# A change to a kernel

A Trainium2 kernel in Tile for eight cores. Each change is traced through the code before it is run; then its result is given, and at the end why.

## The inputs

From the reference program:

~~~python
D_MODEL = 1024
BATCH = 1
SEQ = 1024
DEPTH = 2
GRID_W = 64
CTX_LEN = 256
N_HEADS = 8
N_KV_HEADS = 2
HEAD_DIM = 64
GROUP = N_HEADS // N_KV_HEADS
ATTN_W = N_HEADS * HEAD_DIM
KV_W = N_KV_HEADS * HEAD_DIM
SHORT_W = 512
SHORT_K = 3
CONF_W = 512
CONF_K = 31
N_BRANCH = 3
Q_BLOCK = 128
ROPE_THETA = 10000.0
RMS_EPS = 1e-6
LN_EPS = 1e-5
SPLIT_SIZES = (ATTN_W, KV_W, KV_W, ATTN_W,
               SHORT_W, SHORT_W, SHORT_W, SHORT_W,
               CONF_W, CONF_W, CONF_W,
               N_BRANCH * D_MODEL)
D_IN = sum(SPLIT_SIZES)
K_LO = ATTN_W
V_HI = ATTN_W + 2 * KV_W
kernel_name = "hybrid_gqa_shortconv_conformer_dit_block"
_drawn_inputs = setup_float32
def setup_float32(seed: int = 0) -> dict:
    key = jax.random.key(0)
    ks = jax.random.split(key, 24)
    f32 = jnp.float32
    beta = (8.0 * DEPTH) ** -0.25
    def nrm(k, shape, scale):
        return jax.random.normal(k, shape, f32) * scale
    return {
        "x": nrm(ks[0], (BATCH, SEQ, D_MODEL), 1.0),
        "c": nrm(ks[1], (BATCH, D_MODEL), 1.0),
        "ctx": nrm(ks[2], (BATCH, CTX_LEN, D_MODEL), 1.0),
        "c_ctx": nrm(ks[3], (D_MODEL,), 1.0),
        "w_mod": nrm(ks[4], (DEPTH, D_MODEL, 3 * D_MODEL), D_MODEL ** -0.5),
        "b_mod": nrm(ks[5], (DEPTH, 3 * D_MODEL), 0.02),
        "w_in": nrm(ks[6], (DEPTH, D_MODEL, D_IN), D_MODEL ** -0.5),
        "q_gain": 1.0 + nrm(ks[7], (DEPTH, HEAD_DIM), 0.02),
        "k_gain": 1.0 + nrm(ks[8], (DEPTH, HEAD_DIM), 0.02),
        "w_proj_attn": nrm(ks[9], (DEPTH, ATTN_W, D_MODEL), beta * ATTN_W ** -0.5),
        "w_short_conv": nrm(ks[10], (DEPTH, SHORT_K, SHORT_W), SHORT_K ** -0.5),
        "w_proj_short": nrm(ks[11], (DEPTH, SHORT_W, D_MODEL), beta * SHORT_W ** -0.5),
        "w_conf_dw": nrm(ks[12], (DEPTH, CONF_K, CONF_W), CONF_K ** -0.5),
        "b_conf_dw": nrm(ks[13], (DEPTH, CONF_W), 0.02),
        "conf_ln_g": 1.0 + nrm(ks[14], (DEPTH, CONF_W), 0.02),
        "conf_ln_b": nrm(ks[15], (DEPTH, CONF_W), 0.02),
        "w_proj_conf": nrm(ks[16], (DEPTH, CONF_W, D_MODEL), beta * CONF_W ** -0.5),
        "b_proj_conf": nrm(ks[17], (DEPTH, D_MODEL), 0.02),
        "w_out": nrm(ks[18], (DEPTH, D_MODEL, D_MODEL), beta * D_MODEL ** -0.5),
        "post_ln_g": 1.0 + nrm(ks[19], (DEPTH, D_MODEL), 0.02),
        "post_ln_b": nrm(ks[20], (DEPTH, D_MODEL), 0.02),
    }
def setup_float32(seed=0):
    import zlib
    import numpy as np
    out = dict(_drawn_inputs(seed))
    spreads = {}
    factors = {'ctx': 8.0,
     'c_ctx': 6.027,
     'b_mod': 6.147,
     'q_gain': 8.0,
     'k_gain': 8.0,
     'b_conf_dw': 8.0,
     'conf_ln_g': 58.661,
     'conf_ln_b': 53.441,
     'b_proj_conf': 35.364}
    for name, (base, spread) in spreads.items():
        noise = np.random.default_rng([zlib.crc32(name.encode()), seed]).standard_normal(out[name].shape)
        drawn = base * np.exp(spread * noise) if base else spread * noise
        out[name] = __import__('jax').numpy.asarray(drawn.astype(out[name].dtype))
    for name, factor in factors.items():
        out[name] = (out[name] * factor).astype(out[name].dtype)
    return out
def setup_inputs():
    return {k: jnp.asarray(v).astype(jnp.bfloat16) for k, v in setup_float32(0).items()}
~~~

## The kernel

This version passes the check below. Parts that the changes do not touch are left out, as marked.

~~~python
import numpy as np
import ml_dtypes
import concourse.bass as bass
from concourse import mybir
from concourse.replica_groups import get_dma_mask_from_physical, logical_to_physical_core_id
from concourse.libnrt import PhysicalAddress
BF = mybir.dt.bfloat16
F32 = mybir.dt.float32
I32 = mybir.dt.int32
AF = mybir.ActivationFunctionType
OP = mybir.AluOpType
AX = mybir.AxisListType
GROUPS = [list(range(8))]
ALPHA = (2.0 * 2) ** 0.25
O_Q, O_KV, O_ZA, O_SB, O_SC, O_SH, O_ZS, O_CA, O_CG, O_ZC, O_G = (
    0, 512, 768, 1280, 1792, 2304, 2816, 3328, 3840, 4352, 4864)
KA, KVV, KC, KVC, KL, KW = 0, 256, 386, 450, 482, 546
def input_shard_spec():
    r = ("core_a", "core_b", "hbm")
    return {
        "x": (None, r, None),
        "ctx": (None, r, None),
        "w_mod": (None, None, r),
        "b_mod": (None, r),
    }
C_ID, C_PERM, C_1, C_MK, C_BLK, C_M32, C_N = 0, 128, 256, 259, 263, 265, 297
def _consts():
    p = np.arange(128)
# ... lines 29 to 31 left out
    for i in range(3):
        c[:, C_1 + i] = 1.0 / (512 << i)
    for i in range(4):
        c[i, C_MK + i] = -1.0
        c[64 + i, C_MK + i] = -1.0
    c[p, C_BLK + p // 64] = 0.5 / 64
    c[p, C_M32 + p % 32] = 1.0
    return c.astype(ml_dtypes.bfloat16)
def _rope():
    n = np.arange(1024)
    fr = 10000.0 ** (-np.arange(16) / 16.0)
    tab = np.zeros((8, 128, 256), np.float32)
    for f in range(128):
        d = f % 64
        pos = (n // 64) if d < 32 else (n % 64)
        ang = pos * fr[d % 16]
        sgn = -1.0 if (d % 32) < 16 else 1.0
        tab[:, f, 0:128] = np.cos(ang).reshape(8, 128)
        tab[:, f, 128:256] = (sgn * np.sin(ang)).reshape(8, 128)
    return tab
def kernel(tc, ins, outs):
    nc = tc.nc
    V, S, G, PE = nc.vector, nc.scalar, nc.gpsimd, nc.tensor
# ... lines 55 to 61 left out
    with st:
        P1 = st.enter_context(tc.sbuf_pool(name="persist", bufs=1))
        W2 = st.enter_context(tc.sbuf_pool(name="work2", bufs=2))
        WP = st.enter_context(tc.sbuf_pool(name="weights", bufs=1))
        PP = st.enter_context(tc.psum_pool(name="pproj", bufs=3))
        PS = st.enter_context(tc.psum_pool(name="patt", bufs=3))
        PO = st.enter_context(tc.psum_pool(name="pacc", bufs=2))
        RING = 12 * 8192
        ring = [0, 0]
        def wtile(shape):
            n = 2 * int(np.prod(shape[1:]))
            off = ring[1] if ring[1] + n <= RING else 0
            ring[0] += 1
            ring[1] = off + n
            i = ring[0]
            return WP.tile(shape, BF, name=f"w{i}", tag=f"w{i}", offset=off)
        chain = []
        mods = []
        def wdma(out_, in_, depth=3):
            h = out_.shape[1] // 2
            for a in (0, h):
                d = nc.sync.dma_start(out=out_[:, a:a + h], in_=in_[:, a:a + h])
                if len(chain) == 5:
                    tc.add_manual_dep(d.ins, mods[0].ins.name, mybir.DependencyInfo(mybir.DependencyClass.Sync, mybir.DependencyReason.DATA), reason="modulation first")
                if len(chain) >= depth:
                    tc.add_manual_dep(d.ins, chain[-depth].ins.name, mybir.DependencyInfo(mybir.DependencyClass.Sync, mybir.DependencyReason.DATA), reason="queue depth")
                chain.append(d)
        def pproj(dt=F32, n=512):
            return PP.tile([128, n], dt, name="pp", tag="pp")
        st.enter_context(tc.manual_schedule(engines={mybir.EngineType.PE}))
        c_rows = P1.tile([16, 128], BF, name="c_rows")
        b_rows = P1.tile([6, 128], BF, name="b_rows")
        nc.sync.dma_start(out=c_rows[0:8, :], in_=ins["c"][0].rearrange("(k p) -> k p", p=128))
        cst = P1.tile([128, C_N], BF, name="cst")
# ... lines 96 to 98 left out
        x_nat = P1.tile([128, 1024], BF, name="x_nat", tag="tA")
        ctx_nat = P1.tile([32, 1024], BF, name="ctx_nat", tag="tB")
# ... lines 101 to 106 left out
        prm = P1.tile([100, 128], BF, name="prm")
        row = 0
        R = {}
# ... lines 110 to 113 left out
        rope = P1.tile([128, 256], F32, name="rope")
        dwr = []
        for l in range(2):
            t = P1.tile([128, 128], BF, name=f"dwr{l}")
            V.memset(t[:], 0.0)
            dwr.append(t)
        def load_params_a():
            nc.sync.dma_start(out=rope[:], in_=rope_d[bass.ds(pid_s, 1)].squeeze(0))
        def load_params_b():
            row = 4
            for nm, n in (("w_short_conv", 24), ("b_conf_dw", 8), ("conf_ln_g", 8), ("conf_ln_b", 8),
                          ("b_proj_conf", 16), ("post_ln_g", 16), ("post_ln_b", 16)):
                src = ins[nm]
                src = src.rearrange("l k (c p) -> (l k c) p", p=128) if nm == "w_short_conv" else \
                    src.rearrange("l (c p) -> (l c) p", p=128)
                G.dma_start(out=prm[row:row + n, :], in_=src)
                R[nm] = row
                row += n
        def load_dwr(l):
            w = ins["w_conf_dw"][l]
            for j in range(4):
                nm_ = 8 if j < 3 else 7
                nc.sync.dma_start(out=dwr[l][0:16 * nm_, 32 * j:32 * j + 32],
                                  in_=w[bass.ds(j, nm_, 4), :].rearrange("m (a i) -> m a i", i=32))
        def wchunk_cols(l, col, n):
            t = wtile([128, 8, n])
            wdma(t[:, :, 0:n], ins["w_in"][l].rearrange("(k p) n -> p k n", p=128)[:, :, col:col + n])
            return t
        pc = pproj(BF, 1024)
        pw0 = PS.tile([128, 512], F32, name="pw", tag="ps")
        def heat0(n):
            for _ in range(n):
                PE.matmul(pw0[:, 0:256], ident, cst[:, 0:256], start=True, stop=True, skip_group_check=True)
        heat0(5)
        PE.transpose(pc[:, 0:16], c_rows[0:16, :], ident[0:16, 0:16])
        cth = P1.tile([128, 16], F32, name="cth")
        S.activation(cth[:], pc[:, 0:16], AF.Tanh, scale=0.5)
        csi0 = P1.tile([128, 16], F32, name="csi0")
        V.scalar_tensor_tensor(csi0[:], cth[:], 1.0, pc[:, 0:16], OP.add, OP.mult)
        csk = P1.tile([128, 8, 4], BF, name="csk")
# ... lines 154 to 157 left out
        bmT = P1.tile([128, 6], F32, name="bmT")
        modc = [P1.tile([128, 24, 2], F32, name=f"modc{l}") for l in range(2)]
        def mod_layer(l, wm):
# ... lines 161 to 169 left out
            snd = P1.tile([128, 3, 2], F32, name=f"mod_tx{l}")
# ... lines 171 to 173 left out
            with tc.collective(replica_groups=GROUPS, shared_outs=[dst], sems=1, stream="mod") as cc:
                (rs,) = cc.sems
                inc = cc.remote_dma_broadcast_einops(dst, snd[:].rearrange("p c v -> p (c v)"), remote_sem=rs, repeat="R p c -> S p R c")
                cc.wait_inc(rs, inc, acquire=[dst])
        def mod_cols(l):
            V.tensor_scalar(modc[l][:, 8:16, :], modc[l][:, 8:16, :], 1.0, None, OP.add)
            V.tensor_scalar(modc[l][:, 16:24, :], modc[l][:, 16:24, :], 0.5, None, OP.mult)
# ... lines 181 to 183 left out
        xT = P1.tile([128, 8, 160], BF, name="xT", tag="xT")
        axT = P1.tile([128, 8, 160], BF, name="axT")
# ... lines 186 to 198 left out
        prT = P1.tile([128, 100], F32, name="prT")
        shT = P1.tile([128, 24], BF, name="shT")
        hcb = P1.tile([128, 8], F32, name="hcb")
        hcg = P1.tile([128, 8], F32, name="hcg")
        def params_a():
            pd = pproj(BF, 1024)
            PE.transpose(pd[:, 0:4], prm[0:4, :], ident[0:4, 0:4])
            V.tensor_copy(prT[:, 0:4], pd[:, 0:4])
        def params_b():
            pd = pproj(BF, 1024)
            PE.transpose(pd[:, 0:100], prm[:], ident[0:100, 0:100])
            V.tensor_copy(prT[:, 4:100], pd[:, 4:100])
            a = R["w_short_conv"]
            V.tensor_scalar(shT[:], pd[:, a:a + 24], 0.5, None, OP.mult)
            V.tensor_scalar(hcb[:], prT[:, R["conf_ln_b"]:R["conf_ln_b"] + 8], 0.5, None, OP.mult)
            V.tensor_scalar(hcg[:], prT[:, R["conf_ln_g"]:R["conf_ln_g"] + 8], 0.5, None, OP.mult)
        params_a()
        mkf = P1.tile([128, 4], F32, name="mkf")
        V.tensor_copy(mkf[:], cst[:, C_MK:C_MK + 4])
        permf = P1.tile([128, 128], F32, name="permf")
        V.tensor_copy(permf[:], perm)
        qa = [P1.tile([128, 4, 160], BF, name=f"qa{g}") for g in range(2)]
        kvs = P1.tile([128, KW], BF, name="kvs")
        kvrx = P1.tile([128, 8, KW], BF, name="kvrx")
        vc = P1.tile([128, 2, 130], BF, name="vc")
# ... lines 224 to 232 left out
        hrx = P1.tile([128, 10, 256], BF, name="hrx")
        V.memset(hrx[:, 0, :], 0.0)
        V.memset(hrx[:, 9, :], 0.0)
        hs = P1.tile([128, 4, 64], BF, name="hs")
        V.memset(hs[:], 0.0)
        hp = P1.tile([128, 4, 224], BF, name="hp")
        V.memset(hp[:], 0.0)
        sp = P1.tile([128, 4, 164], BF, name="sp")
        load_params_b()
        def pcol(nm, l, i=0, n=None):
            nn = {"b_proj_conf": 8, "post_ln_g": 8, "post_ln_b": 8, "q_gain": 1, "k_gain": 1}.get(nm, 4)
            c0 = R[nm] + l * nn + i
            return prT[:, c0:c0 + (n or 1)]
        u = P1.tile([128, 8, 160], BF, name="u")
        ulo = P1.tile([128, 8, 32], BF, name="ulo")
        ah1 = P1.tile([128, 8, 128], BF, name="ah1")
        def warm(n, rhs, lhsT=None):
            pw = PS.tile([128, 512], F32, name="pw", tag="ps")
            w = int(np.prod(rhs.shape[1:]))
            o = pw[:, 0:w] if len(rhs.shape) == 2 else pw[:, 0:w].rearrange("p (a b) -> p a b", a=rhs.shape[1])
            for _ in range(n):
                PE.matmul(o, ident if lhsT is None else lhsT, rhs, start=True, stop=True, skip_group_check=True)
        def rsqrt(h, n, dsts, between=lambda: None):
            y = W2.tile([128, n], F32, name="nw_y", tag=f"nwy{n}")
            t = W2.tile([128, n], F32, name="nw_t", tag=f"nwt{n}")
            V.tensor_scalar(y[:].bitcast(I32), h.bitcast(I32), -0.5, float(0x5F3759DF - (1 << 22)), OP.mult, OP.add)
            between()
            for it in range(2):
                if n <= 2:
                    for c in range(n):
                        V.scalar_tensor_tensor(t[:, c:c + 1], y[:, c:c + 1], y[:, c:c + 1], h[:, c:c + 1], OP.mult, OP.mult)
                else:
                    V.tensor_tensor(t[:], y[:], y[:], OP.mult)
                    V.tensor_tensor(t[:], t[:], h, OP.mult)
                between()
                if it == 0:
                    V.scalar_tensor_tensor(y[:], t[:], 1.5, y[:], OP.subtract, OP.mult)
                else:
                    for d_ in dsts:
                        V.scalar_tensor_tensor(d_, t[:], 1.5, y[:], OP.subtract, OP.mult)
        def ln_cols(zt, zq, nk, ones, cx, heat=None):
            n = 2 if cx else 1
            nt = 160 if cx else 128
            pst = pproj()
            if heat:
                warm(heat[0], zq[:, 2:4, :])
            for a, src, on in ((0, zt, ones[0]), (n, zq, ones[1])):
                for c in range(n):
                    for k in range(nk):
                        PE.matmul(pst[:, a + c:a + c + 1], src[:, k, 32 * c:32 * c + 128], on, start=(k == 0), stop=(k == nk - 1))
            if heat:
                warm(heat[1], zq[:, 6:8, :])
            mn = W2.tile([128, n], F32, name="lnm", tag=f"lnm{n}")
            V.tensor_copy(mn[:], pst[:, 0:n])
            x = W2.tile([128, n], F32, name="lnx", tag=f"lnx{n}")
            V.scalar_tensor_tensor(x[:], mn[:], 0.5, mn[:], OP.mult, OP.mult)
            V.scalar_tensor_tensor(x[:], pst[:, n:2 * n], 0.5e-5, x[:], OP.add, OP.subtract)
            yb = W2.tile([128, 2, n], BF, name="lnyb", tag=f"lnyb{n}")
            rsqrt(x[:], n, [yb[:, 0, :]])
            V.tensor_tensor(yb[:, 1, :], mn[:], yb[:, 0, :], OP.mult)
            if heat:
                ab = ln_bcast(yb, n, nt)
                warm(heat[2], zq[:, 4:6, :], yb[:, 0, 0:1].to_broadcast([128, 128]))
                return lambda: ab
            return lambda: ln_bcast(yb, n, nt)
        def ln_bcast(yb, n, nt):
            pb = pproj()
            for i in range(2):
                for c in range(n):
                    PE.matmul(pb[:, nt * i + 128 * c:nt * i + 128 * c + (32 if c else 128)], yb[:, i, c:c + 1].to_broadcast([128, 128]),
                              ident[:, 96:128] if c else ident, start=True, stop=True)
            ab = W2.tile([128, 2, 160], BF, name="lnab", tag="lnab")
            S.activation(ab[:, :, 0:nt], pb[:, 0:2 * nt].rearrange("p (i n) -> p i n", n=nt), AF.Copy)
            return ab
        def make_D(l):
            pd = pproj(BF, 1024)
            PE.transpose(pd[:, 0:128], dwr[l][:], ident)
            wd = P1.tile([128, 128], BF, name="wd", tag="wd")
            V.tensor_scalar(wd[:], pd[:, 0:128], 0.5, None, OP.mult)
            D = P1.tile([128, 128, 32], BF, name="D", tag="D")
            mk = cst[:, C_M32:C_M32 + 32].unsqueeze(1)
            for i in range(4):
                G.tensor_tensor(D[:, 32 * i:32 * i + 32, :], wd[:, 32 * i:32 * i + 32].unsqueeze(2).to_broadcast([128, 32, 32]),
                                mk.to_broadcast([128, 32, 32]), OP.mult)
            return D
        def make_sg(l):
            sg = P1.tile([128, 12, 128], BF, name="sg", tag="sg")
            src = shT[:, 12 * l:12 * l + 12]
            G.affine_select(out=sg[:], in_=src.unsqueeze(2).to_broadcast([128, 12, 128]),
                            pattern=[[0, 12], [-1, 128]], compare_op=OP.is_equal, fill=0.0, base=0, channel_multiplier=1)
            return sg
        heat0(8)
        mod_cols(0)
        uc32 = P1.tile([128, 8, 32], F32, name="uc32")
# ... lines 327 to 336 left out
        def layer(l):
# ... lines 338 to 345 left out
            def mm(ps, w, n):
                for k in range(8):
                    PE.matmul(ps, w(k), u[:, k, 0:n], start=(k == 0), stop=(k == 7))
            def proj(w, cols, n):
                ps = pproj()
                v = ps[:, 0:len(cols) * n].rearrange("p (c n) -> p c n", n=n)
                for i, c in enumerate(cols):
                    mm(v[:, i, :], (lambda k: w[:, k, 128 * c:128 * c + 128]), n)
                return v
            def norm_stat(pv, n, cx):
                nn = 160 if cx else 128
                sq = W2.tile([128, 4, 160], BF, name="sq", tag="sq", bufs=1)
                S.activation(sq[:, 0:n, 0:nn], pv, AF.Square)
                nc_ = 4 * n if cx else 2 * n
                pss = PO.tile([128, 512], F32, name="pss", tag="po")
                for j in range(n):
                    PE.matmul(pss[:, 2 * j:2 * j + 2], sq[:, j, 0:128], blk2, start=True, stop=True)
                    if cx:
                        PE.matmul(pss[:, 2 * n + 2 * j:2 * n + 2 * j + 2], sq[:, j, 32:160], blk2, start=True, stop=True)
                x = W2.tile([128, 16], F32, name="ssx", tag="ssxc")
                V.tensor_scalar(x[:, 0:nc_], pss[:, 0:nc_], 0.5e-6, None, OP.add)
                y = W2.tile([128, 16], F32, name="ssy", tag="ssy")
                yhl = W2.tile([128, 2, 16], BF, name="yhl", tag="yhl")
                rsqrt(x[:, 0:nc_], nc_, [yhl[:, 0, 0:nc_], y[:, 0:nc_]])
                V.tensor_tensor(yhl[:, 1, 0:nc_], y[:, 0:nc_], yhl[:, 0, 0:nc_], OP.subtract)
                return yhl
            def norm_rope(pv, n, j0, ntot, yhl, cx, gain, sink):
                nn = 160 if cx else 128
                py = PO.tile([128, 512], F32, name="py", tag="po")
                yv = py[:, 0:n * nn].rearrange("p (c n) -> p c n", n=nn)
                for i in range(n):
                    for hl in range(2):
                        for c in range(2 if cx else 1):
                            for g in range(2):
                                col = 2 * ntot * c + 2 * (j0 + i) + g
                                PE.matmul(yv[64 * g:64 * g + 64, i, 128 * c:128 * c + (32 if c else 128)], yhl[:, hl, col:col + 1].to_broadcast([128, 64]),
                                          ident[:, 96:128] if c else ident, start=(hl == 0 and c == 0), stop=(hl == 1), skip_group_check=True)
                qdt = F32 if l == 0 else BF
                qn = W2.tile([128, n, nn], qdt, name="qn", tag="qn")
                V.scalar_tensor_tensor(qn[:], pv, gain, yv, OP.mult, OP.mult)
                return lambda: rope_stage(qn, n, ntot, sink)
            def rope_stage(qn, n, ntot, sink):
                pr = PO.tile([128, 512], F32, name="pr", tag="po")
                prv = pr[:, 0:n * 128].rearrange("p (c n) -> p c n", n=128)
                PE.matmul(prv, permf[:] if l == 0 else perm, qn[:, :, 0:128], start=True, stop=True)
                t1 = W2.tile([128, n, 128], F32, name="rt1", tag="rt", bufs=3)
                cosb = rope[:, 0:128].unsqueeze(1).to_broadcast([128, n, 128])
                sinb = rope[:, 128:256].unsqueeze(1).to_broadcast([128, n, 128])
                (V if ntot == 1 else G).tensor_tensor(t1[:], qn[:, :, 0:128], cosb, OP.mult)
                t2 = W2.tile([128, n, 128], F32, name="rt2", tag="rt", bufs=3)
                V.tensor_tensor(t2[:], prv, sinb, OP.mult)
                sink(t1, t2, qn)
# ... lines 398 to 414 left out
            def ksink(t1, t2, qn):
                V.tensor_tensor(kvs[0:64, 0:128], t1[0:64, 0, :], t2[0:64, 0, :], OP.add)
                V.tensor_tensor(kvs[64:128, 128:256], t1[64:128, 0, :], t2[64:128, 0, :], OP.add)
                for g in range(2):
                    b = slice(64 * g, 64 * g + 64)
                    V.tensor_copy(kvs[b, KC + 32 * g:KC + 32 * g + 32], qn[b, 0, 128:160])
                    if l == 0:
                        V.tensor_tensor(kvs[b, KL + 32 * g:KL + 32 * g + 32], qn[b, 0, 128:160], kvs[b, KC + 32 * g:KC + 32 * g + 32], OP.subtract)
            qraw = P1.tile([128, 4, 160], F32, name="qraw")
            def q_proj(h):
                ps = pproj()
                v = ps[:, 0:2 * nt].rearrange("p (c n) -> p c n", n=nt)
                for i in range(2):
                    j = 2 * h + i
                    for k in range(8):
                        for g in range(2):
                            PE.matmul(v[64 * g:64 * g + 64, i, :], w_q[:, k, 256 * g + 64 * j:256 * g + 64 * j + 64], u[:, k, 0:nt], start=(k == 0), stop=(k == 7))
                qe = S.activation(qraw[:, 2 * h:2 * h + 2, 0:nt], v, AF.Copy)
            def qsink(j0):
                def f(t1, t2, qn):
                    jj = slice(j0, j0 + 2)
                    V.tensor_tensor(qa[0][0:64, jj, 0:128], t1[0:64], t2[0:64], OP.add)
                    G.tensor_tensor(qa[1][64:128, jj, 0:128], t1[64:128], t2[64:128], OP.add)
                    if l == 0:
                        V.tensor_copy(qa[0][0:64, jj, 128:160], qn[0:64, :, 128:160])
                        G.tensor_copy(qa[1][64:128, jj, 128:160], qn[64:128, :, 128:160])
                return f
            kraw = P1.tile([128, 1, 160], F32, name="kraw")
# ... lines 443 to 451 left out
            def conf_g(h):
                pg = proj(w_cg, [2 * h, 2 * h + 1], nt)
                tg = W2.tile([128, 2, 160], BF, name="tg", tag="ev", bufs=3)
                te = S.activation(tg[:, :, 0:nt], pg, AF.Tanh, scale=0.5)
                tgs[h] = tg
                if l == 0 and h == 1:
                    ax = S.activation(axT[:], xT[:], AF.Copy, scale=ALPHA)
                    tc.add_manual_dep(ax.ins, te.ins.name, mybir.DependencyInfo(mybir.DependencyClass.Sync, mybir.DependencyReason.DATA), reason="not needed yet")
            def conf_a(h):
                tg = tgs[h]
                pa = proj(w_ca, [2 * h, 2 * h + 1], nt)
                V.scalar_tensor_tensor(hp[:, 2 * h:2 * h + 2, 15:143], tg[:, :, 0:128], 1.0, pa[:, :, 0:128], OP.add, OP.mult)
                if l == 0:
                    V.scalar_tensor_tensor(hp[:, 2 * h:2 * h + 2, 173:205], tg[:, :, 128:160], 1.0, pa[:, :, 128:160], OP.add, OP.mult)
# ... lines 466 to 486 left out
            W = {}
            def short_a(h):
                if h == 0:
                    W["sc"] = wchunk_cols(l, O_SC, 512)
                pg = proj(W["sc"], [2 * h, 2 * h + 1], nt)
                tg = W2.tile([128, 2, 160], BF, name="tg2", tag="tg2")
                S.activation(tg[:, :, 0:nt], pg, AF.Copy)
                W["tg", h] = tg
            def short_b(h):
                if h == 0:
                    W["sh"] = wchunk_cols(l, O_SH, 512)
                pa = proj(W["sh"], [2 * h, 2 * h + 1], nt)
                tg = W["tg", h]
                V.tensor_tensor(sp[:, 2 * h:2 * h + 2, 1:129], tg[:, :, 0:128], pa[:, :, 0:128], OP.mult)
                if l == 0:
                    V.tensor_tensor(sp[:, 2 * h:2 * h + 2, 131:163], tg[:, :, 128:160], pa[:, :, 128:160], OP.mult)
# ... lines 503 to 521 left out
            gt = P1.tile([128, 24, 160], BF, name="gt", tag="gt")
            def gate_unit(q, h):
                if h == 0:
                    W["g", q] = wchunk_cols(l, O_G + 512 * q, 512)
                pg = proj(W["g", q], [2 * h, 2 * h + 1], nt)
                S.activation(gt[:, 4 * q + 2 * h:4 * q + 2 * h + 2, 0:nt], pg, AF.Tanh, scale=0.5)
            def silu_unit(col, name, h):
                if h == 0:
                    W[name] = wchunk_cols(l, col, 512)
                    W[name + "t"] = P1.tile([128, 4, 160], BF, name=name, tag=name)
                t = W[name + "t"]
                pz = proj(W[name], [2 * h, 2 * h + 1], nt)
                th = W2.tile([128, 2, 160], BF, name="th", tag="ev", bufs=3)
                S.activation(th[:, :, 0:nt], pz, AF.Tanh, scale=0.5)
                V.scalar_tensor_tensor(t[:, 2 * h:2 * h + 2, 0:nt], th[:, :, 0:nt], 1.0, pz, OP.add, OP.mult)
            nv = 190 if l == 0 else 128
            hw = nv + 28
            H = [P1.tile([128, 4, 218], BF, name=f"H{q}") for q in range(4)]
            hc2 = P1.tile([128, 4, 160], BF, name="hc2")
            hq = P1.tile([128, 4, 160], BF, name="hq")
            def halo_in():
# ... lines 543 to 553 left out
                for q in range(4):
                    for j in range(4):
                        d_, s_ = H[q][32 * j:32 * j + 32, :, 0:hw], hp[32 * q:32 * q + 32, :, j:j + hw]
                        (V if j < 2 else G).tensor_copy(d_, s_)
            def conv_unit(c):
                Dv = W["D"][:].rearrange("p (m c q) i -> p m c q i", m=8, q=4)
                pcv = pproj()
                for m_ in range(8):
                    for q in range(4):
                        PE.matmul(pcv[32 * q:32 * q + 32, 0:nv], Dv[:, m_, c, q, :], H[q][:, c, 4 * m_:4 * m_ + nv], start=(m_ == 0), stop=(m_ == 7), tile_position=(0, 32 * q))
                b_ = pcol("b_conf_dw", l, c)
                V.tensor_scalar(hc2[:, c, 0:128], pcv[:, 0:128], b_, None, OP.add)
                if l == 0:
                    V.tensor_scalar(hc2[:, c, 128:160], pcv[:, 158:190], b_, None, OP.add)
                V.tensor_tensor(hq[:, c, 0:nt], hc2[:, c, 0:nt], hc2[:, c, 0:nt], OP.mult)
            def conf_ln():
                W["cln"] = ln_cols(hc2, hq, 4, (cst[:, C_1:C_1 + 1], cst[:, C_1 + 1:C_1 + 2]), cxq)
            def conf_ln2():
                ab = W["cln"]()
                hn = hc2
                V.tensor_tensor(hn[:, :, 0:nt], hc2[:, :, 0:nt], ab[:, 0:1, 0:nt].to_broadcast([128, 4, nt]), OP.mult)
                V.tensor_tensor(hn[:, :, 0:nt], hn[:, :, 0:nt], ab[:, 1:2, 0:nt].to_broadcast([128, 4, nt]), OP.subtract)
                s1 = P1.tile([128, 4, 160], BF, name="s1", tag="s1")
                for c in range(4):
                    th = W2.tile([128, 160], BF, name="thc", tag="thc")
                    S.activation(th[:, 0:nt], hn[:, c, 0:nt], AF.Tanh, scale=hcg[:, 4 * l + c:4 * l + c + 1], bias=hcb[:, 4 * l + c:4 * l + c + 1])
                    yy = W2.tile([128, 160], BF, name="yyc", tag="yyc")
                    V.tensor_scalar(yy[:, 0:nt], hn[:, c, 0:nt], pcol("conf_ln_g", l, c), pcol("conf_ln_b", l, c), OP.mult, OP.add)
                    V.scalar_tensor_tensor(s1[:, c, 0:nt], th[:, 0:nt], 1.0, yy[:, 0:nt], OP.add, OP.mult)
                W["s1"] = s1
            yb = P1.tile([128, 4, 160], BF, name="yb")
            yc = P1.tile([128, 4, 160], BF, name="yc")
            ya = P1.tile([128, 4, 160], BF, name="ya")
            def yc_unit():
                V.scalar_tensor_tensor(yc[:, :, 0:nt], W["s1"][:, :, 0:nt], 0.25, W["szct"][:, :, 0:nt], OP.mult, OP.mult)
            def sb_unit(h):
                if h == 0:
                    W["sb"] = wchunk_cols(l, O_SB, 512)
                pb = proj(W["sb"], [2 * h, 2 * h + 1], nt)
                ss = W["szst"]
                V.tensor_tensor(ss[:, 2 * h:2 * h + 2, 0:nt], pb, ss[:, 2 * h:2 * h + 2, 0:nt], OP.mult)
            nv2 = 162 if l == 0 else 128
            def short_conv(h):
                ss = W["szst"]
                pcv = pproj()
                pv = pcv[:, 0:2 * nv2].rearrange("p (c n) -> p c n", n=nv2)
                for i in range(2):
                    c = 2 * h + i
                    for k in range(3):
                        PE.matmul(pv[:, i, :], W["sg"][:, 4 * k + c, :], sp[:, c, k:k + nv2], start=(k == 0), stop=(k == 2))
                V.tensor_tensor(yb[:, 2 * h:2 * h + 2, 0:128], pv[:, :, 0:128], ss[:, 2 * h:2 * h + 2, 0:128], OP.mult)
                if l == 0:
                    V.tensor_tensor(yb[:, 2 * h:2 * h + 2, 128:160], pv[:, :, 130:162], ss[:, 2 * h:2 * h + 2, 128:160], OP.mult)
            wos = []
            def load_wo():
                for h in range(2):
                    wo = wtile([128, 8, 512])
                    wdma(wo[:], ins["w_out"][l].rearrange("(k p) n -> p k n", p=128)[:, :, 512 * h:512 * h + 512])
                    wos.append(wo)
            def gate_wo():
                gr = P1.tile([128, 2, 512], BF, name="gr", tag="tA")
                gbf = P1.tile([128, 8], BF, name="gbf")
                V.tensor_copy(gbf[:].unsqueeze(2), modc[1][:, 16:24, 0:1])
                for h in range(2):
                    pg = pproj()
                    for i in range(4):
                        PE.matmul(pg[:, 128 * i:128 * i + 128], gbf[:, 4 * h + i:4 * h + i + 1].to_broadcast([128, 128]), ident, start=True, stop=True)
                    S.activation(gr[:, h, :], pg[:], AF.Copy)
                W["gr"] = gr
            def gate_wo_piece(i):
                h, k = i // 4, 2 * (i % 4)
                w_ = wos[h][:, k:k + 2, :]
                V.tensor_tensor(w_, w_, W["gr"][:, h, :].unsqueeze(1).to_broadcast([128, 2, 512]), OP.mult)
            def mod_next():
                wm1 = wtile([128, 8, 384])
                wdma(wm1[:, :, 0:384], ins["w_mod"][1].rearrange("(k p) n -> p k n", p=128))
                mod_layer(1, wm1)
                load_dwr(1)
            def U(f, *a):
                return lambda: f(*a)
            def seq(*fs):
                def run():
                    for f in fs:
                        f()
                return run
# ... lines 639 to 651 left out
            def fl(n=1):
                for _ in range(n):
                    if fill:
                        fill.pop(0)()
            def ctx_v():
                vcc = W2.tile([128, 8, 32], BF, name="vcc", tag="vcc", bufs=1)
                V.tensor_copy(vcc[:], kvrx[:, :, KVC:KVC + 32])
                pt_ = pproj(BF, 1024)
                for i in range(2):
                    PE.transpose(pt_[:, 128 * i:128 * i + 128], vcc[:, 4 * i:4 * i + 4, :].rearrange("p a b -> p (a b)"), ident)
                for t in range(2):
                    S.activation(vc[:, t, :].rearrange("p (g d) -> p g d", g=2)[:, :, 0:64], pt_[:, 128 * t:128 * t + 128].rearrange("p (g d) -> p g d", g=2), AF.Copy)
            fl(4 if last else 2)
            mx = W2.tile([128, 8, 3], F32, name="mx", tag="mx")
            for j in range(4):
                for q in range(2):
                    for g in range(2):
                        lo = 64 * g
                        ps = PS.tile([128, 512], F32, name="ps", tag="ps")
# ... lines 671 to 676 left out
            for jp in range(2):
                for g in range(2):
                    lo = 64 * g
                    ps = PS.tile([128, 512], F32, name="ps", tag="ps")
# ... lines 681 to 685 left out
            m = W2.tile([128, 8], BF, name="m", tag="m")
            V.tensor_reduce(m[:], mx[:], AX.X, OP.max)
            if l == 0:
                mc = W2.tile([32, 8], BF, name="mc", tag="mc")
                for jp in range(2):
                    for g in range(2):
                        lo = 64 * g
                        ps = PS.tile([128, 512], F32, name="ps", tag="ps")
# ... lines 694 to 699 left out
            for g in range(2):
                a0 = 64 - 64 * g
                pm = PS.tile([128, 512], F32, name="ps", tag="ps")[a0:a0 + 4, 0:160]
# ... lines 703 to 712 left out
            pog = [PO.tile([128, 512], F32, name="po", tag="po") for g in range(2)]
            steps = [(r, g) for r in range(10) for g in range(2)]
            pts = {}
            def score(r, g):
                ps = PS.tile([128, 512], F32, name="ps", tag="ps")
# ... lines 718 to 725 left out
                pt = W2.tile([128, 512], BF, name="pt", tag="pt", bufs=4)
                S.activation(pt[:], ps[:], AF.Exp, scale=0.125)
                pts[r, g] = pt
            def pvmm(r, g):
                pt = pts.pop((r, g))
                rhs = kvrx[:, r, KVV + 65 * g:KVV + 65 * g + 65] if r < 8 else vc[:, r - 8, 65 * g:65 * g + 65]
                for j in range(4):
                    PE.matmul(pog[g][:, 65 * j:65 * j + 65], pt[:, 128 * j:128 * j + 128], rhs, start=(r == 0 and j == 0), stop=(r == 9), skip_group_check=True)
# ... lines 734 to 739 left out
            if l == 0:
                ptc = []
                for t in range(2):
                    ps = PS.tile([128, 512], F32, name="ps", tag="ps")
# ... lines 744 to 748 left out
                    pt = W2.tile([128, 512], BF, name="pt", tag="pt", bufs=4)
# ... lines 750 to 755 left out
            oN = P1.tile([128, 8, 64], BF, name="oN")
            for g in range(2):
                pv = pog[g][:, 0:260].rearrange("p (j d) -> p j d", d=65)
                rec = W2.tile([128, 4], F32, name="rec", tag="rec")
                V.reciprocal(rec[:].unsqueeze(2), pv[:, :, 64:65])
                V.tensor_tensor(oN[:, 4 * g:4 * g + 4, :], pv[:, :, 0:64], rec[:].unsqueeze(2).to_broadcast([128, 4, 64]), OP.mult)
            if l == 0:
                oNc = P1.tile([32, 8, 64], BF, name="oNc")
                for g in range(2):
                    poc = PS.tile([128, 512], F32, name="ps", tag="ps")
# ... lines 766 to 769 left out
                    rec = W2.tile([128, 4], F32, name="rec", tag="rec")
# ... lines 771 to 781 left out
            mg = P1.tile([128, 8, 160], BF, name="mg")
            def br(b, w, yv, d0):
# ... lines 784 to 788 left out
                mt = W2.tile([128, 2, 160], BF, name="mt", tag="mt", bufs=5)
                g_ = gt[:, 8 * b + d0:8 * b + d0 + 2, 0:nt]
                if b == 2:
                    cb = W2.tile([128, 2, 160], BF, name="cb", tag="ev", bufs=3)
# ... lines 793 to 799 left out
            pT = PO.tile([128, 1024], BF, name="pT", tag="po")
# ... lines 801 to 803 left out
            if l == 0:
                pT2 = PO.tile([128, 1024], BF, name="pT2", tag="po")
# ... lines 806 to 817 left out
            if not last:
                mod_cols(1)
                AB = P1.tile([128, 4, 8], F32, name="AB")
# ... lines 821 to 824 left out
                agb = P1.tile([128, 2, 8], F32, name="agb")
                V.tensor_scalar(agb[:, 0, :], pcol("post_ln_g", 0, 0, 8), ALPHA, None, OP.mult)
                V.tensor_scalar(agb[:, 1, :], pcol("post_ln_b", 0, 0, 8), ALPHA, None, OP.mult)
                z = P1.tile([128, 8, 160], BF, name="z")
                zq = P1.tile([128, 8, 160], BF, name="zq", tag="xT")
                def wo_one(d):
                    v = pproj()[:, 0:nt]
                    for k in range(8):
                        PE.matmul(v, wos[d // 4][:, k, 128 * (d % 4):128 * (d % 4) + 128], mg[:, k, 0:nt], start=(k == 0), stop=(k == 7))
                    return v
                def wo_mm(d0, ks, v=None):
                    if v is None:
                        v = pproj()[:, 0:2 * nt].rearrange("p (c n) -> p c n", n=nt)
                    for i in range(2):
                        d = d0 + i
                        for k in ks:
                            PE.matmul(v[:, i, :], wos[d // 4][:, k, 128 * (d % 4):128 * (d % 4) + 128], mg[:, k, 0:nt], start=(k == 0 and i == 0), stop=(k == 7), skip_group_check=True)
                    return v
                for d0 in range(0, 8, 2):
                    if d0 == 0:
                        pow_ = [wo_mm(0, range(6)), wo_mm(2, range(6))]
                        wo_mm(0, range(6, 8), pow_[0])
                        wo_mm(2, range(6, 8), pow_[1])
                    v = pow_[d0 // 2] if d0 < 4 else wo_mm(d0, range(8)) if d0 < 6 else None
                    vs = [v[:, 0, :], v[:, 1, :]] if v is not None else [wo_one(d0), wo_one(d0 + 1)]
                    for i in range(2):
                        d = d0 + i
                        V.scalar_tensor_tensor(z[:, d, 0:128], vs[i][:, 0:128], modc[0][:, 16 + d, 0:1], axT[:, d, 0:128], OP.mult, OP.add)
                        V.scalar_tensor_tensor(z[:, d, 128:160], vs[i][:, 128:160], modc[0][:, 16 + d, 1:2], axT[:, d, 128:160], OP.mult, OP.add)
                        if d0 == 6:
                            S.activation(zq[:, d, :], z[:, d, :], AF.Square)
                    if d0 < 6:
                        S.activation(zq[:, d0:d0 + 2, :], z[:, d0:d0 + 2, :], AF.Square)
                pst = pproj()
                def stat(src, col, on, ks):
                    for c in range(2):
                        for k in ks:
                            PE.matmul(pst[:, col + c:col + c + 1], src[:, k, 32 * c:32 * c + 128], on, start=(k == 0 and col + c == 0), stop=(k == 7), skip_group_check=True)
                o1, o2 = cst[:, C_1 + 1:C_1 + 2], cst[:, C_1 + 2:C_1 + 3]
                stat(z, 0, o1, range(6))
                stat(zq, 2, o2, range(6))
                stat(z, 0, o1, range(6, 8))
                mb = W2.tile([128, 2], BF, name="lnmb", tag="lnmb", bufs=1)
                S.activation(mb[:], pst[:, 0:2], AF.Copy)
                stat(zq, 2, o2, range(6, 8))
                pbm, pbr = pproj(), pproj()
                def bcast(pb, src):
                    for c in range(2):
                        PE.matmul(pb[:, 128 * c:128 * c + (32 if c else 128)], src[:, c:c + 1].to_broadcast([128, 128]), ident[:, 96:128] if c else ident, start=True, stop=True)
                bcast(pbm, mb)
                warm(11, zq[:, 6:8, :])
                mn = W2.tile([128, 2], F32, name="lnm", tag="lnm2")
                V.tensor_copy(mn[:], pst[:, 0:2])
                x = W2.tile([128, 2], F32, name="lnx", tag="lnx2")
                V.scalar_tensor_tensor(x[:], mn[:], 0.5, mn[:], OP.mult, OP.mult)
                V.scalar_tensor_tensor(x[:], pst[:, 2:4], 0.5e-5, x[:], OP.add, OP.subtract)
                ab = W2.tile([128, 2, 160], BF, name="lnab", tag="lnab")
                S.activation(ab[:, 1, :], pbm[:, 0:160], AF.Copy)
                zn = z
                cx_, lt = slice(128, 160), slice(0, 128)
                G.tensor_tensor(z[:, :, cx_], z[:, :, cx_], ab[:, 1:2, cx_].to_broadcast([128, 8, 32]), OP.subtract)
                subs = list(range(8))
                def sub():
                    if subs:
                        k = subs.pop(0)
                        V.tensor_tensor(z[:, k, lt], z[:, k, lt], ab[:, 1, lt], OP.subtract)
                yb = W2.tile([128, 2], BF, name="lnyb", tag="lnyb2")
                rsqrt(x[:], 2, [yb[:]], between=sub)
                while subs:
                    sub()
                bcast(pbr, yb)
                S.activation(ab[:, 0, :], pbr[:, 0:160], AF.Copy)
                warm(9, zq[:, 4:6, :], yb[:, 0:1].to_broadcast([128, 128]))
                G.tensor_tensor(z[:, :, cx_], z[:, :, cx_], ab[:, 0:1, cx_].to_broadcast([128, 8, 32]), OP.mult)
                for op_, a_ in ((OP.mult, AB[:, 2, :]), (OP.add, AB[:, 3, :])):
                    dst = u if op_ == OP.add else z
                    G.tensor_tensor(dst[:, :, cx_], z[:, :, cx_], a_.unsqueeze(2).to_broadcast([128, 8, 32]), op_)
                for k in range(0, 8, 2):
                    V.tensor_tensor(zn[:, k:k + 2, lt], z[:, k:k + 2, lt], ab[:, 0:1, lt].to_broadcast([128, 2, 128]), OP.mult)
                for d in range(8):
                    if d in (0, 1, 3, 5):
                        S.activation(u[:, d, lt], zn[:, d, lt], AF.Identity, scale=AB[:, 0, d:d + 1], bias=AB[:, 1, d:d + 1])
                    else:
                        V.tensor_scalar(u[:, d, lt], zn[:, d, lt], AB[:, 0, d:d + 1], AB[:, 1, d:d + 1], OP.mult, OP.add)
                pend.append((zn, agb))
            else:
                gb = P1.tile([128, 2, 1024], BF, name="gb", tag="D")
                S.dma_start(out=gb[:, 0, :], in_=ins["post_ln_g"][1:2, :].to_broadcast([128, 1024]))
                S.dma_start(out=gb[:, 1, :], in_=ins["post_ln_b"][1:2, :].to_broadcast([128, 1024]))
                bst = P1.tile([128, 3, 6], F32, name="bst")
                pos = {}
                for n_, (a, b) in enumerate(((0, 512), (512, 896), (896, 1024))):
                    po = (PO if n_ < 2 else PS).tile([128, 512], F32, name="po", tag="po" if n_ < 2 else "ps")
# ... lines 918 to 927 left out
                COLS = ((0, 256), (256, 640), (640, 1024))
                fo = P1.tile([128, 1024], BF, name="fo", tag="tB")
                fr = WP.tile([128, 7 * 1024], BF, name="fr", tag="fr", offset=ring[1] if ring[1] + 14336 <= RING else 0)
                ftb = P1.tile([128, 1024], F32, name="ftb", tag="gt")
                with tc.manual_schedule(engines={mybir.EngineType.DVE, mybir.EngineType.PE}):
                    mv = P1.tile([128, 2], F32, name="mv")
                    V.bn_aggr(mv[:], bst[:].rearrange("p a b -> p (a b)"))
                    x = P1.tile([128, 1], F32, name="fx")
                    V.tensor_scalar(x[:], mv[:, 1:2], 0.5, 0.5e-5, OP.mult, OP.add)
                    def norm_mul(a, b):
                        V.scalar_tensor_tensor(ftb[:, a:b], pos[a, b] if (a, b) in pos else pos[a], mv[:, 0:1], gb[:, 0, a:b], OP.subtract, OP.mult)
                    y = P1.tile([128, 1], F32, name="fy")
                    pieces = [(0, 128), (128, 256), (256, 384)]
                    rsqrt(x[:], 1, [y[:]], between=lambda: norm_mul(*pieces.pop(0)) if pieces else None)
                    def norm_add(a, b):
                        V.scalar_tensor_tensor(fo[:, a:b], ftb[:, a:b], y[:], gb[:, 1, a:b], OP.mult, OP.add)
                    norm_add(0, 256)
                    norm_mul(384, 512)
                    norm_mul(512, 640)
                    norm_add(256, 640)
                    norm_mul(640, 896)
                    norm_mul(896, 1024)
                    norm_add(640, 1024)
                G.memset(fr[:].bitcast(F32), 0.0)
# ... lines 952 to 954 left out
                        def phys(r):
                            return logical_to_physical_core_id(arm.logical - me + r, arm.node_id_4, trn_type="TRN2")
# ... lines 957 to 975 left out
~~~

## The check

Each version is built for the chip and then run in the instruction-level simulator with its race detector on. The run must end, and the outputs must be finite and agree with the reference within bounds. A version can fail by a data race, a semaphore race, a deadlock, NaN or inf, wrong values, a read of memory that it has not written, or a refusal by the build. The simulator fills memory that was never written with NaN and refuses most reads of bytes that still belong to an earlier tile. Tile gives a tile its slot at its first write; tiles of one tag take their slots in the order in which the code first writes them, while other ready work may be reordered; a deadlock over slots is found when the kernel is built.

## Change 1, to the kernel above

~~~diff
--- before.py
+++ after.py
@@ -252,24 +252,14 @@
             o = pw[:, 0:w] if len(rhs.shape) == 2 else pw[:, 0:w].rearrange("p (a b) -> p a b", a=rhs.shape[1])
             for _ in range(n):
                 PE.matmul(o, ident if lhsT is None else lhsT, rhs, start=True, stop=True, skip_group_check=True)
+        mhalf = P1.tile([128, 16], F32, name="mhalf")
+        V.memset(mhalf[:], -0.5)
         def rsqrt(h, n, dsts, between=lambda: None):
-            y = W2.tile([128, n], F32, name="nw_y", tag=f"nwy{n}")
             t = W2.tile([128, n], F32, name="nw_t", tag=f"nwt{n}")
-            V.tensor_scalar(y[:].bitcast(I32), h.bitcast(I32), -0.5, float(0x5F3759DF - (1 << 22)), OP.mult, OP.add)
-            between()
-            for it in range(2):
-                if n <= 2:
-                    for c in range(n):
-                        V.scalar_tensor_tensor(t[:, c:c + 1], y[:, c:c + 1], y[:, c:c + 1], h[:, c:c + 1], OP.mult, OP.mult)
-                else:
-                    V.tensor_tensor(t[:], y[:], y[:], OP.mult)
-                    V.tensor_tensor(t[:], t[:], h, OP.mult)
+            G.tensor_tensor(t[:], h, mhalf[:, 0:n], OP.pow)
+            for d_ in dsts:
+                V.tensor_scalar(d_, t[:], 0.7071067811865476, None, OP.mult)
                 between()
-                if it == 0:
-                    V.scalar_tensor_tensor(y[:], t[:], 1.5, y[:], OP.subtract, OP.mult)
-                else:
-                    for d_ in dsts:
-                        V.scalar_tensor_tensor(d_, t[:], 1.5, y[:], OP.subtract, OP.mult)
         def ln_cols(zt, zq, nk, ones, cx, heat=None):
             n = 2 if cx else 1
             nt = 160 if cx else 128
~~~

### Trace

1. The diff has one hunk, in and above `rsqrt`.
 - Added: `mhalf`, a persistent SBUF tile [128,16] F32, filled by `V.memset(mhalf[:], -0.5)`.
 - Removed: the work tile `y` with tags `nwy{n}`, the bit-trick seed, the first `between()`, and the two-trip loop `for it in range(2)` with its squaring and update instructions.
 - Added: `G.tensor_tensor(t[:], h, mhalf[:, 0:n], OP.pow)`, then `for d_ in dsts:` with one `V.tensor_scalar` by 0.7071067811865476.
 - Kept as a context line: `between()` at the deeper indentation, which now belongs to the `for d_ in dsts` body. No PSUM tile, semaphore or ring offset is named.

2. Is the arithmetic the same? In `ln_cols`, `h` is 0.5·mean² taken from the statistic plus 0.5e-5. The old seed subtracts `1 << 22` from the constant because `h` is half the true argument X = 2h. Each old trip computes t = h·y² and (t − 1.5)·y. The sign flips twice, so the old result is X^-0.5. The new one is (X/2)^-0.5 · 0.70710678 = √2 · X^-0.5 / √2 = X^-0.5. The values agree, and more exactly than two Newton trips would give. The factor is placed after the power and every destination gets it, so this suspicion is answered by the algebra.

3. Are the operands of the new Pool instruction legal in place? The Trainium skill's page on the PSUM buffer states that GpSimd cannot touch PSUM. The `h` arguments are `x[:]` in `ln_cols`, `x[:, 0:nc_]` in `norm_stat`, `x[:]` in the layer-0 post norm and `x[:]` named `fx` in the last block. All four come from `W2` or `P1`, which are SBUF pools. `t` is from `W2` and `mhalf` from `P1`. Shapes: `h` is [128,n] and `mhalf[:, 0:n]` is [128,n]. The largest n is `nc_ = 4 * n`; `sq` holds 4 columns, so `nc_` is at most 16, and `mhalf` has 16. All are F32. Whether the Pool engine's elementwise form accepts `OP.pow` the Trainium skill does not say; nothing printed decides it either way.

4. Who orders the new cross-engine reads? `mhalf` is written once by Vector before `rsqrt` is defined, hence before any call, and each Pool read is a dependency on a tracked tile. `x` is written by Vector and read by Pool; `t` is written by Pool and read by Vector. Tile generates the semaphores for all three. `t` has tag `nwt{n}` in a two-buffer pool; its only readers are the Vector multiplications that follow at once, so a slot is freed by work already ahead of the next user.

5. Can the Pool instruction close a wait cycle with the last block, where `manual_schedule` fixes DVE and PE order? DVE order there is `bn_aggr`, the `x` computation, the multiplication into `y`, then the pieces. Pool's power needs `x` and `mhalf` only. The Vector multiplication needs `t`. Pool's later `G.memset(fr...)` comes after in the code and needs no result of that block. No instruction the power waits on is behind the Vector multiplication, so no loop appears. Space grows by 64 bytes of `mhalf` per partition before padding, while the `nwy` tags disappear.

6. How often does `between` run now? Old count: one call after the seed plus one in each of two trips, 3 in all, whatever the length of `dsts`. New count: one call per destination. Callers:
 - `ln_cols`: `dsts` has 1 entry, `between` is the empty default.
 - `norm_stat`: 2 entries, empty default.
 - Layer-0 post norm: `rsqrt(x[:], 2, [yb[:]], between=sub)`, 1 entry, so one `sub()`, on k = 0. The caller continues with `while subs: sub()`, which runs k = 1 to 7. All eight subtractions happen before the first multiplication by `ab[:, 0:1, lt]`. That caller drains the remainder itself.
 - Last block: `rsqrt(x[:], 1, [y[:]], between=lambda: norm_mul(*pieces.pop(0)) if pieces else None)`, 1 entry, so one call.

7. Does the last block drain its pieces? `pieces = [(0, 128), (128, 256), (256, 384)]`. The single call pops (0,128) and runs `norm_mul(0, 128)`, which writes `ftb[:, 0:128]`. After `rsqrt` returns, `pieces` still holds (128,256) and (256,384), and no later line pops it. The explicit writers afterwards are `norm_mul(384, 512)`, `norm_mul(512, 640)`, `norm_mul(640, 896)` and `norm_mul(896, 1024)`. Columns 128 to 383 of `ftb` therefore have no writer under that tile's name: `ftb` is created a few lines above and `norm_mul` is its only visible producer.

8. Who reads those columns? The first reader is `norm_add(0, 256)`, `V.scalar_tensor_tensor(fo[:, a:b], ftb[:, a:b], y[:], gb[:, 1, a:b], ...)`. It reads `ftb[:, 0:256]`, of which 128 to 255 are unwritten: bytes 512 to 1023 of the slot in each partition. Then `norm_add(256, 640)` reads 256 to 383, bytes 1024 to 1535, also unwritten.

9. What lies in those bytes? `ftb` has `tag="gt"` in `P1`, with one buffer, shared with `gt` of [128,24,160] BF, 7680 bytes per partition. `ftb` takes 4096 of them at its first write, `norm_mul(0, 128)`. Bytes 512 to 1535 last belonged to `gt`, where `gate_unit` put the Tanh results. So the read meets bytes still belonging to an earlier tile, or, in row gaps, older ones. The simulator refuses such a read, so the run stops before a comparison of values. Had it been allowed, a quarter of the output columns would be wrong.

10. Could a reordering or another engine supply the columns? DVE is in code order in that block, and no printed Pool or Scalar instruction names `ftb` in these lines. The missing writes are absent from the program, so no schedule restores them.

11. Weighing. The read of `ftb[:, 128:256]` in `norm_add(0, 256)` is certain on every schedule and arrives in the last layer's final norm. The one rival that would come earlier is a build refusal of `OP.pow` on the Pool engine, which no printed line establishes. Races and cycles were followed and closed. The forecast is a refused read of bytes that this tile never wrote.

Verdict before the run: it reads memory that it has not written, or goes out of bounds (chance of passing: 3 in 100).

### Result

The version read memory that it had not written, or went out of bounds.

~~~text
concourse.bass_interp.WorkerFailure: Worker process crashed during simulation: 1 (exit code 1), 2 (exit code 1), 3 (exit code 1), 4 (exit code 1), 5 (exit code 1), 6 (exit code 1), 7 (exit code 1), 8 (exit code 1)
Worker 1 raised RuntimeError: Attempt to read data for sbuf tensor ftb_3720 (id: 319) accessed memory that's potentially conflicting with
- gt_628 (line 512, id: 72)
- gt_2477 (line 512, id: 215)
~~~

## Trying a fix

Steps 7 to 9 found this fault. The message's `ftb_3720` is read by `norm_add(0, 256)` while columns 128 to 255 still belong to the layers' `gt_628` and `gt_2477`. Writers for (128, 256) and (256, 384) must each run before the `norm_add` that reads those columns, so this caller drains `pieces`, as the layer-0 caller drains `subs`.

~~~diff
--- before.py
+++ after.py
@@ -930,4 +930,6 @@
                     pieces = [(0, 128), (128, 256), (256, 384)]
                     rsqrt(x[:], 1, [y[:]], between=lambda: norm_mul(*pieces.pop(0)) if pieces else None)
+                    while pieces:
+                        norm_mul(*pieces.pop(0))
                     def norm_add(a, b):
                         V.scalar_tensor_tensor(fo[:, a:b], ftb[:, a:b], y[:], gb[:, 1, a:b], OP.mult, OP.add)
~~~

All seven `norm_mul` pieces now run, covering columns 0 to 1023 without gap, and each precedes the `norm_add` that reads it. No tile or space is added, and Pool's power waits on nothing behind the drained pieces. The failing run had already reached the final norm, so the build accepts `OP.pow`. What remains is a value error or a race in the output stage that the crash hid, which seems unlikely. Chance of passing: 92 in 100.

The patched version passed the check.

The run confirms that draining `pieces` cures the fault and that no second fault lay behind it in the check; the patched version was not run on a chip. The Pool power stays. All three pieces now follow the Vector multiplication that waits for Pool's `t`.

## Why change 1 failed

The rule comes from the check: most reads of bytes that still belong to an earlier tile are refused, this one among them, and only a write under the new tile's name takes them over. Before the change `between()` ran three times inside `rsqrt`, once after the seed and once in each of two trips, which was exactly the length of `pieces`.

By the code the output would be wrong on a chip too (not run): columns 128 to 383 of `fo` would be formed from old gate bytes read as F32.

The trace in hindsight. The forecast was right. Step 7 decided it, and steps 8 and 9 follow it to the bytes. The doubt about `OP.pow` on Pool in steps 3 and 11 is settled for this check: the program was built and simulated, and the patched version passes with the same Pool operation. Step 10's claim that no other instruction fills the columns covers printed lines only; the refused read bears it out. The arithmetic equality in step 2 was not tested by the failing run, which stopped first; the patched version's outputs agree with the reference within the bounds. The trace named no second fault, and the patched run showed none.

To carry over. When a change alters how often a helper calls its callback, count the calls before and after for each caller. Check that every item of a work list still runs before its result is read, either because the helper calls often enough, as it did for `pieces` before the change, or because the caller drains the rest, as `while subs: sub()` does.
